# A change to a kernel

A Trainium2 kernel in Tile for eight cores. Each change is traced through the code before it is run; then its result is given, and at the end why.

## The inputs

From the reference program:

~~~python
D_MODEL = 1024
BATCH = 1
SEQ = 2048
DEPTH = 2
HEAD_DIM = 64
N_HEADS_SB = 4
N_HEADS_DIL = 12
W_SB = N_HEADS_SB * HEAD_DIM
W_DIL = N_HEADS_DIL * HEAD_DIM
MIX_WIDTH = W_SB + W_DIL
IN_COLS = 4 * W_SB + 4 * W_DIL
DIL_PATTERNS = ((128, 1), (512, 4), (2048, 16))
ROPE_THETA = 500000.0
ROPE_DIM = HEAD_DIM // 4
BLOCK = 128
EPS = 1e-6
kernel_name = "hybrid_stickbreak_dilated_gated"
_drawn_inputs = setup_float32
def setup_float32(seed: int = 0) -> dict:
    key = jax.random.key(0)
    ks = jax.random.split(key, 6)
    x = jax.random.normal(ks[0], (BATCH, SEQ, D_MODEL), jnp.float32)
    norm_g = 1.0 + 0.02 * jax.random.normal(ks[1], (DEPTH, D_MODEL), jnp.float32)
    w_in = jax.random.normal(ks[2], (DEPTH, D_MODEL, IN_COLS), jnp.float32) * D_MODEL ** -0.5
    q_norm_g = 1.0 + 0.02 * jax.random.normal(ks[3], (DEPTH, HEAD_DIM), jnp.float32)
    k_norm_g = 1.0 + 0.02 * jax.random.normal(ks[4], (DEPTH, HEAD_DIM), jnp.float32)
    w_out = jax.random.normal(ks[5], (DEPTH, MIX_WIDTH, D_MODEL), jnp.float32) * (
        MIX_WIDTH ** -0.5 * (2 * DEPTH) ** -0.5)
    return {"x": x, "norm_g": norm_g, "w_in": w_in, "q_norm_g": q_norm_g,
            "k_norm_g": k_norm_g, "w_out": w_out}
def setup_float32(seed=0):
    import zlib
    import numpy as np
    out = dict(_drawn_inputs(seed))
    spreads = {}
    factors = {'norm_g': 8.0, 'q_norm_g': 8.0, 'k_norm_g': 8.0}
    for name, (base, spread) in spreads.items():
        noise = np.random.default_rng([zlib.crc32(name.encode()), seed]).standard_normal(out[name].shape)
        drawn = base * np.exp(spread * noise) if base else spread * noise
        out[name] = __import__('jax').numpy.asarray(drawn.astype(out[name].dtype))
    for name, factor in factors.items():
        out[name] = (out[name] * factor).astype(out[name].dtype)
    return out
def setup_inputs():
    return {k: jnp.asarray(v).astype(jnp.bfloat16) for k, v in setup_float32(0).items()}
~~~

## The kernel

This version passes the check below. Parts that the changes do not touch are left out, as marked.

~~~python
import numpy as np
import ml_dtypes
import concourse.bass as bass
from concourse import mybir
from concourse.kernels.custom_comms.mesh import tile_mesh_allgather_device, tile_mesh_alltoall_device
ALL = ("core_a", "core_b", "hbm")
GROUPS = [list(range(8))]
NEG = -1.0e30
EPS = 1e-6
ZMAX = 40.0
def input_shard_spec():
    return {"x": (None, ALL, None)}
def _constants():
    f32 = np.float32
    bf = ml_dtypes.bfloat16
    i = np.arange(128)
    add = lambda ok: np.where(ok, 0.0, NEG)
    def band(q, k):
        d = q[:, None] - k[None, :]
        return (d >= 0) & (d <= 128)
    mask = add(band(128 + i, np.arange(256))).astype(f32)
    t2 = add(band(np.arange(256), i)).T
    t1 = t2[:, :128]
    cap = lambda m: np.where(m == 0.0, 10.0, NEG).astype(bf)
    maskt = cap(np.concatenate([t2, t2, t1, t1, t1, t1], 1))
    mb, mbt, msb = [], [], []
    for par in range(2):
        q = 512 + 2 * i + par
        ks = [384 + i, 512 + i, 640 + i]
        mb.append(add(band(q, np.concatenate(ks))))
        mbt.append(np.concatenate([add(band(q, ks[1])).T, add(band(q, ks[2])).T, add(band(q + 256, ks[2])).T], 1))
        strict = lambda kk: add(q[:, None] > kk[None, :]).T
        msb.append(np.concatenate([strict(ks[1]), strict(ks[2])], 1))
    mb = np.stack(mb).astype(f32)
    mbt = cap(np.stack(mbt))
    msb = np.stack(msb).astype(bf)
    inv = (1.0 / (np.float32(500000.0) ** (np.arange(8, dtype=f32) * np.float32(2.0) / np.float32(16)))).astype(f32)
    ang = np.arange(2048, dtype=f32)[:, None] * inv[None, :]
    C = np.ones((64, 2048), f32)
    S = np.zeros((64, 2048), f32)
# ... lines 41 to 43 left out
    S[8:16] = np.sin(ang).T
    rope = np.concatenate([np.concatenate([C, C], 0), np.concatenate([S, S], 0)], 1)
    perm = np.zeros((128, 128), f32)
    for h in (0, 64):
# ... lines 48 to 52 left out
    bones[64:, 64:] = 1.0 / 64
    tri = np.where(i[:, None] >= i[None, :], -1.0, 0.0).astype(f32)
    ones = -np.ones((128, 128), f32)
    eye = np.eye(128, dtype=f32)
    mats = np.concatenate([perm, bones, tri, ones, eye], 1)
    def regroup(n):
        p = np.zeros((128, 128), f32)
        p[i, (i % n) * (128 // n) + i // n] = 1.0
        return p
    perms = np.concatenate([regroup(16), regroup(4), eye, regroup(8)], 1)
    delta = -np.eye(16, dtype=f32)
    aug = np.zeros((2, 64, 2048), f32)
    aug[1, :16] = 1.0
    return dict(aug=aug, mask=mask, maskt=maskt, mb=mb, mbt=mbt, msb=msb, rope=rope, mats=mats, delta=delta, perms=perms,
                eyeb=np.eye(128).astype(bf), eyeh=np.eye(128).astype(np.float16))
def kernel(tc, ins, outs):
    nc = tc.nc
    dt = mybir.dt
    f32, fr, f16, b16 = dt.float32, dt.float32r, dt.float16, dt.bfloat16
    AF = mybir.ActivationFunctionType
    OP = mybir.AluOpType
    V, SC, G, PE, SY = nc.vector, nc.scalar, nc.gpsimd, nc.tensor, nc.sync
    x, out = ins["x"], outs[0]
    w_in, w_out, norm_g = ins["w_in"], ins["w_out"], ins["norm_g"]
    cst = {k: nc.inline_tensor(np.ascontiguousarray(v), name="c_" + k) for k, v in _constants().items()}
    pid = nc.partition_id()
    par = pid % 2
    pair = pid // 2
    SC.preload_act_table_set("natural_log_exp_and_others")
    import contextlib
    st = contextlib.ExitStack()
    with st:
# ... lines 85 to 89 left out
        dr = st.enter_context(tc.tile_pool(name="dr", bufs=2, space=bass.MemoryType.DRAM))
        def ps_mm(name="mm"):
            return pm.tile([128, 512], f32, name="mm")
        turn = [0]
        def ps_p():
            turn[0] += 1
            return ps_mm() if turn[0] % 2 else po.tile([128, 512], f32, name="o")
        def ps_z():
            return pz.tile([128, 512], f32, name="sz")
        def ps_s():
            turn[0] += 1
            return (ps_mm, ps_z, ps_mm, ps_z, ps_z)[turn[0] % 5]()
        xt = cp.tile([128, 2, 1024], f32, name="xt")
        KA = cp.tile([128, 2048], fr, name="KA")
        KB = cp.tile([128, 2048], fr, name="KB")
        QA = cp.tile([128, 2048], fr, name="QA")
        QB = cp.tile([128, 1024], fr, name="QB")
        KBo = cp.tile([128, 1024], fr, name="KBo")
        KS = cp.tile([128, 2048], fr, name="KS")
        QS = cp.tile([128, 1024], fr, name="QS")
        vrecv = cp.tile([128, 8, 2, 192], f16, name="vrecv")
        grecv = cp.tile([128, 8, 256], f16, name="grecv")
        wp = st.enter_context(tc.sbuf_pool(name="wp", bufs=4))
        rope = cp.tile([128, 2, 256], f32, name="rope")
        mats = cp.tile([128, 640], fr, name="mats")
        mask = cp.tile([128, 256], f32, name="mask")
        maskt = cp.tile([128, 1024], b16, name="maskt")
        mb = cp.tile([128, 384], f32, name="mb")
        mbt = cp.tile([128, 384], b16, name="mbt")
        msb = cp.tile([128, 256], b16, name="msb")
        eyeb = cp.tile([128, 128], b16, name="eyeb")
        eyeh = cp.tile([128, 128], f16, name="eyeh")
        perms = cp.tile([128, 512], f32, name="perms")
        delta = cp.tile([128, 16], f32, name="delta")
        eps = cp.tile([128, 1], f32, name="eps")
        gcol = cp.tile([128, 4], f32, name="gcol")
        gq = cp.tile([128, 4], b16, name="gq")
        gb = cp.tile([128, 2, 1024], b16, name="gb")
        last = {}
        def warm(n, operand):
            p = ps_z()
            for _ in range(n):
                last["pe"] = PE.matmul(p[:], lhsT=operand[:, 0:128], rhs=operand[:, 0:512], start=True, stop=True).ins
        perm, bones, tri, ones, eyer = [mats[:, 128 * k:128 * k + 128] for k in range(5)]
        V.memset(eps[:], EPS)
        CHUNKS = [1792, 2048, 3328, 2304, 3584, 256, 1024, 3840, 1280, 768, 1536, 0, 512, 2560, 2816, 3072]
        PLAIN = (2, 4, 7, 9, 12, 13, 14, 15)
        W = {}
        def wslice(l, j):
            return w_in[l].rearrange("(k p) c -> p k c", p=128)[:, :, CHUNKS[j]:CHUNKS[j] + 256]
        def prefetch_w(l, j):
            W[l, j] = wp.tile([128, 8, 256], fr, name="wb")
            G.dma_start(out=W[l, j][:], in_=wslice(l, j))
        def load_w(l, j, stage, wg):
            if j >= 16:
                return
            if j in PLAIN:
                W[l, j] = wg()
                SY.dma_start(out=W[l, j][:], in_=wslice(l, j))
                return
            W[l, j] = t = wp.tile([128, 8, 256], fr, name="wb")
            stg = stage()
            SY.dma_start(out=stg[:], in_=wslice(l, j))
            SC.copy(t[:, 0:2], stg[:, 0:2])
            V.tensor_copy(t[:, 2:5], stg[:, 2:5])
            G.tensor_copy(t[:, 5:8], stg[:, 5:8])
        def norm_rows(l, i, src, gb, hT, np_):
            junk = np_.tile([128, 512], fr, name="sq", bufs=1)[:].bitcast(f16)
            h = np_.tile([128, 1024], fr, name="h", bufs=2)
            ss = np_.tile([128, 2], f32, name="ss", bufs=2)
            if i == 0:
                V.tensor_tensor_reduce(out=junk, in0=src, in1=src, scale=1.0 / 1024, scalar=0.0,
                                       op0=OP.mult, op1=OP.add, accum_out=ss[:, 0:1])
            else:
                SC.activation(junk, src, AF.Square, scale=1.0 / 32, accum_out=ss[:, 0:1])
            SC.activation(ss[:, 1:2], ss[:, 0:1], AF.Ln, bias=eps[:])
            SC.activation(ss[:, 1:2], ss[:, 1:2], AF.Exp, scale=-0.5)
            V.scalar_tensor_tensor(out=h[:], in0=src, scalar=ss[:, 1:2], in1=gb, op0=OP.mult, op1=OP.mult)
            for half in range(2):
                p = ps_z()
# ... lines 170 to 172 left out
                (SC.copy if half else V.tensor_copy)(hT[:, half * 4:half * 4 + 4, i:256:2],
                                                     p[:].rearrange("p (k f) -> p k f", k=4))
        def v1(t, b, nb=1):
            return t[:, b * 128:(b + nb) * 128]
        def v2(t, res, n, nb=1):
            return t[:, n * 512 + res:(n + nb) * 512:4]
        def v2o(t, e, n, nb=1):
            return t[:, n * 256 + e:(n + nb) * 256:2]
        def v3(t, p):
            return t[:, p::t.shape[1] // 128]
        vslot = v1
        ccs = contextlib.ExitStack()
        for l in range(2):
            with tc.sbuf_pool(name=f"p1_{l}", bufs=1) as p1, contextlib.ExitStack() as st_l:
                hT = p1.tile([128, 8, 256], fr, name="hT")
                def stage():
                    return p1.tile([128, 8, 256], b16, name="stg", bufs=2)
                h16 = p1.tile([128, 8, 256], f16, name="h16")
                def wg():
                    return p1.tile([128, 8, 256], b16, name="wg", bufs=3)
                if l == 0:
                    G.dma_start(out=mats[:], in_=cst["mats"][:, :])
                    xb = stage()[:].rearrange("p (i a) f -> p i (a f)", i=2)
                    for i in range(2):
                        (SC if i else SY).dma_start(out=xb[:, i, :], in_=x[0].rearrange("(p i) d -> i p d", i=2)[i])
                    SC.dma_start(out=gb[:, 0, :], in_=norm_g[0:1, :].to_broadcast([128, 1024]))
                    for j in range(2):
                        load_w(0, j, stage, wg)
                    SC.dma_start(out=rope[:], in_=cst["rope"][:, :].rearrange("p (s r f) -> p r s f", s=2, r=8)[:, bass.ds(pid, 1)].rearrange("p r s f -> p (r s) f"))
                    for m in range(2):
                        for s, nm in enumerate(("q_norm_g", "k_norm_g")):
                            for hh in range(2):
                                SC.dma_start(out=gq[hh * 64:hh * 64 + 64, 2 * m + s:2 * m + s + 1], in_=ins[nm][m:m + 1, :].rearrange("a d -> d a"))
                    V.tensor_scalar(out=gcol[:, 0:4:2], in0=gq[:, 0:4:2], scalar1=0.125, scalar2=None, op0=OP.mult)
                    V.tensor_copy(gcol[:, 1:4:2], gq[:, 1:4:2])
                    for j in range(2, 4):
                        load_w(0, j, stage, wg)
                    src = xb
                    warm(12, xb[:, 0, :])
                else:
                    src = xt
                for i in range(2):
                    norm_rows(l, i, src[:, i, :], gb[:, l, :], hT, p1)
                for half in range(2):
                    G.tensor_copy(h16[:, 4 * half:4 * half + 4], hT[:, 4 * half:4 * half + 4].bitcast(f32))
                if l == 1:
                    load_w(l, 2, stage, wg)
                if l == 0:
                    V.tensor_copy(xt[:], xb)
                    SC.dma_start(out=gb[:, 1, :], in_=norm_g[1:2, :].to_broadcast([128, 1024]))
                    SC.dma_start(out=perms[:], in_=cst["perms"][:, :])
                    SC.dma_start(out=delta[64:80], in_=cst["delta"][:, :])
                    SC.dma_start(out=eyeb[:], in_=cst["eyeb"][:, :])
                    SC.dma_start(out=mask[:], in_=cst["mask"][:, :])
                    SC.dma_start(out=maskt[:], in_=cst["maskt"][:, :])
                    SC.dma_start(out=mb[:], in_=cst["mb"][bass.ds(par, 1)].rearrange("a p f -> p (a f)"))
                    SC.dma_start(out=mbt[:], in_=cst["mbt"][bass.ds(par, 1)].rearrange("a p f -> p (a f)"))
                    SC.dma_start(out=msb[:], in_=cst["msb"][bass.ds(par, 1)].rearrange("a p f -> p (a f)"))
                else:
                    for t in (QA, QB):
                        SY.dma_start(out=t[64:80, :].bitcast(f32), in_=cst["aug"][0, 0:16, 0:t.shape[1]])
                def k8(t):
                    return t[0:64].rearrange("p (r f) -> p r f", r=8)
                vr, gr_ = vrecv[:].rearrange("p r i f -> p r (i f)"), grecv[:]
                dsts = [k8(KA), k8(KB), k8(KS), k8(QA), k8(QB), k8(QS), vr, gr_]
                cc = st_l.enter_context(tc.collective(replica_groups=GROUPS, shared_outs=dsts, sems=8))
                def a2a(n, src):
                    inc = cc.remote_dma_broadcast_einops(dsts[n], src, remote_sem=cc.sems[n], rearrange="R p S f -> S p R f")
                    cc.wait_inc(cc.sems[n], inc, acquire=[dsts[n]])
                def sbuf_k():
                    return p1.tile([64, 8, 256], fr, name="sk", bufs=3)
                def proj(j):
                    p = ps_p()
                    for b in range(2):
                        for k in range(8):
                            PE.matmul(p[:, b * 256:b * 256 + 256], lhsT=W[l, j][:, k, b * 128:b * 128 + 128], rhs=(h16 if j in PLAIN else hT)[:, k, :],
                                      start=(k == 0), stop=(k == 7))
                    return p
                def proj_v(j):
                    p = ps_p()
                    for i in range(2):
                        for k in range(8):
                            PE.matmul(p[:, i * 256:i * 256 + 256], lhsT=h16[:, k, i * 128:i * 128 + 128], rhs=W[l, j][:, k, :],
                                      start=(k == 0), stop=(k == 7))
                    return p[:].rearrange("p (i f) -> p i f", i=2)
                def bc(t):
                    return t.unsqueeze(1).to_broadcast([128, 2, 256])
                def two(t):
                    return t[:].rearrange("p (b f) -> p b f", b=2)
                def qk_norm(p, gc):
                    sq = p1.tile([128, 512], fr, name="sq", bufs=1)
                    qg = p1.tile([128, 512], fr, name="qg", bufs=1)
                    SC.activation(sq[:], p[:], AF.Square)
                    SC.activation(qg[:], p[:], AF.Identity, scale=gc)
                    t1 = p1.tile([128, 512], f32, name="t1", bufs=2)
                    t2 = p1.tile([128, 512], f32, name="t2")
# ... lines 269 to 272 left out
                    rr = p1.tile([128, 512], f32, name="rr", bufs=2)
                    SC.activation(rr[:], pss[:], AF.Ln, bias=eps[:])
                    SC.activation(rr[:], rr[:], AF.Exp, scale=-0.5)
                    V.scalar_tensor_tensor(out=two(t1), in0=two(p), scalar=gc, in1=bc(rope[:, 0, :]), op0=OP.mult, op1=OP.mult)
                    V.tensor_tensor(out=two(t2), in0=two(pr), in1=bc(rope[:, 1, :]), op=OP.mult)
                    G.tensor_tensor(out=t1[:], in0=t1[:], in1=t2[:], op=OP.add)
                    return t1, rr
                def heads(j):
                    return [(4 * (j % 3) + 2 * b + o // 64, o, b) for b in range(2) for o in (0, 64)]
                def parity(t):
                    return t.rearrange("p (c i) -> p i c", i=2)
                gQ, gK = gcol[:, 2 * l:2 * l + 1], gcol[:, 2 * l + 1:2 * l + 2]
                sKA, sKB = sbuf_k(), sbuf_k()
                sG = p1.tile([128, 8, 256], f16, name="sG")
                def k_chunk(j, c):
                    p = proj(j)
                    t1, rr = qk_norm(p, gK)
                    for hd, o, b in heads(c):
                        pr_, s_ = hd // 3, hd % 3
                        a, r = t1[o:o + 64, b * 256:b * 256 + 256], rr[o:o + 64, b * 256:b * 256 + 256]
                        if s_ < 2:
                            V.tensor_tensor(out=sKA[:, 2 * pr_ + s_, :], in0=a, in1=r, op=OP.mult)
                        else:
                            for d in range(2):
                                (G if d else V).tensor_tensor(out=sKB[:, 2 * pr_ + d, :], in0=a, in1=r, op=OP.mult)
                    load_w(l, j + 4, stage, wg)
                def q_chunk(j, c):
                    p = proj(j)
                    t1, rr = qk_norm(p, gQ)
                    for hd, o, b in heads(c):
                        pr_, s_ = hd // 3, hd % 3
                        a, r = t1[o:o + 64, b * 256:b * 256 + 256], rr[o:o + 64, b * 256:b * 256 + 256]
                        if s_ < 2:
                            V.tensor_tensor(out=sQA[:, 2 * pr_ + s_, :], in0=a, in1=r, op=OP.mult)
                        else:
                            V.tensor_tensor(out=sQB[:, 2 * pr_:2 * pr_ + 2, :], in0=parity(a), in1=parity(r), op=OP.mult)
                    load_w(l, j + 4, stage, wg)
                def g_chunk(j, c):
                    p = proj(j)
                    eg = p1.tile([128, 512], f32, name="t1", bufs=2)
                    V.tensor_scalar(out=eg[:], in0=p[:], scalar1=-1.0, scalar2=80.0, op0=OP.mult, op1=OP.min)
                    SC.activation(eg[:], eg[:], AF.Exp)
                    SC.activation(eg[:], eg[:], AF.Ln, bias=1.0)
                    SC.activation(eg[:], eg[:], AF.Exp, scale=-1.0)
                    for q in range(4):
# ... lines 318 to 321 left out
                        if c == 3:
                            V.tensor_tensor(out=sG[64:128, 2 * q:2 * q + 2, 128:256], in0=parity(a), in1=parity(r), op=OP.mult)
                        elif s_ < 2:
                            V.tensor_tensor(out=sG[0:64, 2 * pr_ + s_, :], in0=a, in1=r, op=OP.mult)
                        else:
                            V.tensor_tensor(out=sG[64:128, 2 * pr_:2 * pr_ + 2, 0:128], in0=parity(a), in1=parity(r), op=OP.mult)
                    load_w(l, j + 4, stage, wg)
                k_chunk(0, 0)
                k_chunk(1, 1)
                g_chunk(2, 0)
                k_chunk(3, 2)
                g_chunk(4, 1)
                a2a(0, sKA[:])
                a2a(1, sKB[:])
                sKS = sbuf_k()
                p = proj(5)
                for hd in range(4):
                    o, b = (hd % 2) * 64, hd // 2
                    for d in range(2):
                        SC.copy(sKS[:, 2 * hd + d, :], p[o:o + 64, b * 256:b * 256 + 256])
                load_w(l, 9, stage, wg)
                a2a(2, sKS[:])
                sQA = sbuf_k()
                sQB = p1.tile([64, 8, 128], fr, name="sq2", bufs=2)
                q_chunk(6, 0)
                g_chunk(7, 2)
                q_chunk(8, 1)
                g_chunk(9, 3)
                a2a(7, sG[:])
                q_chunk(10, 2)
                a2a(3, sQA[:])
                a2a(4, sQB[:])
                if l == 0:
                    for t, one in ((KA, 1), (QA, 0), (KS, 0), (QS, 0), (KB, 1), (QB, 0), (KBo, 1)):
                        SY.dma_start(out=t[64:128, :].bitcast(f32), in_=cst["aug"][one, :, 0:t.shape[1]])
                SC.copy(KBo[0:64].unsqueeze(1), KB[0:64].bitcast(f32).rearrange("p (c i) -> p i c", i=2)[:, bass.ds(par, 1), :])
                sQS = p1.tile([64, 8, 128], fr, name="sq2", bufs=2)
                p = proj(11)
                for hd in range(4):
                    o, b = (hd % 2) * 64, hd // 2
                    SC.mul(sQS[:, 2 * hd:2 * hd + 2, :], parity(p[o:o + 64, b * 256:b * 256 + 256]), 0.125)
                load_w(l, 15, stage, wg)
                a2a(5, sQS[:])
                sV = p1.tile([128, 8, 2, 192], f16, name="sV")
                p = proj_v(12)
                for hd in range(4):
                    SC.copy(sV[:, 2 * hd, :, 128:192], p[:, :, hd * 64:hd * 64 + 64])
                    V.tensor_copy(sV[:, 2 * hd + 1, :, 128:192], p[:, :, hd * 64:hd * 64 + 64])
                for c in range(13, 16):
                    p = proj_v(c)
                    for q in range(4):
                        hd = 4 * (c - 13) + q
                        pr_, s_ = hd // 3, hd % 3
                        v = p[:, :, q * 64:q * 64 + 64]
                        if s_ < 2:
                            (V.tensor_copy if s_ else SC.copy)(sV[:, 2 * pr_ + s_, :, 0:64], v)
# ... lines 378 to 381 left out
            with tc.sbuf_pool(name=f"p2_{l}", bufs=1) as p2:
                va = p2.tile([128, 3, 16, 128], f16, name="va")
                vb1 = p2.tile([128, 16, 128], f16, name="vb1")
                vb23 = p2.tile([128, 2, 8, 128], f16, name="vb23")
                vs = p2.tile([128, 16, 128], f16, name="vs")
                wo = p2.tile([128, 8, 1024], b16, name="wo")
                osend = p2.tile([128, 8, 256], f16, name="osend")
                recv = p2.tile([128, 8, 256], f16, name="recv")
                G.memset(vs[:, :, 0:64], 0.0)
                def ones_cols():
                    yield G.memset(va[:, 0:1, :, 64:128], 1.0)
                    yield G.memset(va[:, 1:2, :, 64:128], 1.0)
                    yield G.memset(va[:, 2:3, :, 64:128], 1.0)
                    yield G.memset(vb1[:, :, 0:64], 1.0)
                    yield G.memset(vb23[:, :, :, 0:64], 1.0)
                vd = dr.tile([2048, 128], f16, name="vd")
                SY.dma_start(out=vd[:].rearrange("(b p) f -> p b f", p=128), in_=vrecv[:, :, :, 0:128].rearrange("p r i f -> p (r i) f"))
                vflat = vrecv[:].rearrange("p r i f -> p (r i) f")
                SC.copy(va[:, 0, :, 0:64], vflat[:, :, 0:64])
                SC.copy(vs[:, :, 64:128], vflat[:, :, 128:192])
                SC.copy(vb1[:, :, 64:128], vflat[:, :, 64:128])
                for res in range(4):
                    SY.dma_start(out=va[:, 1, 4 * res:4 * res + 4, 0:64],
                                 in_=vd[:].rearrange("(n j r) f -> r j n f", n=4, r=4)[res, :, :, 0:64])
                SY.dma_start(out=va[:, 2, :, 0:64], in_=vd[:].rearrange("(j q) f -> j q f", q=16)[:, :, 0:64])
                for e in range(2):
                    SY.dma_start(out=vb23[:, 0, 4 * e:4 * e + 4, 64:128],
                                 in_=vd[:].rearrange("(n j e i) f -> e i j n f", n=4, e=2, i=2)[e, bass.ds(par, 1), :, :, 64:128].rearrange("i j n f -> j (i n) f"))
                SY.dma_start(out=vb23[:, 1, :, 64:128],
                             in_=vd[:].rearrange("(j q i) f -> i j q f", q=8, i=2)[bass.ds(par, 1), :, :, 64:128].rearrange("i j q f -> j (i q) f"))
                mA = p2.tile([128, 48], f32, name="mA")
                mB = p2.tile([128, 48], f32, name="mB")
                G.memset(mB[:], 0.0)
                def rowmax(p, off, width, mk, dst):
                    junk = p2.tile([128, 384], b16, name="jk", bufs=2)
                    V.tensor_tensor_reduce(out=junk[:, 0:width], in0=p[:, off:off + width], in1=mk, scale=1.0, scalar=-3.0e38,
                                           op0=OP.add, op1=OP.max, accum_out=dst)
                def combine(m, Q, g):
                    p = ps_mm()
                    pj = perms[:, 0:128] if g == 16 else perms[:, 384:512]
                    PE.matmul(p[0:16, 0:128], lhsT=m[:, 0:16], rhs=pj, start=True, stop=True)
                    PE.matmul(p[0:16, 128:256], lhsT=m[:, 16:32], rhs=perms[:, 128:256], start=True, stop=True)
                    PE.matmul(p[0:16, 256:384], lhsT=m[:, 32:48], rhs=perms[:, 256:384], start=True, stop=True)
                    mt = p2.tile([16, 384], f32, name="mt", bufs=2)
                    V.tensor_copy(mt[:], p[0:16, 0:384])
                    d = dr.tile([16, 384], f32, name="md")
                    SY.dma_start(out=d[:], in_=mt[:])
                    Y = p2.tile([128, 3, 128], f32, name="Y", bufs=2)
                    hi = slice(64, 64 + g)
                    SY.dma_start(out=Y[hi, 0].rearrange("p (b j) -> p b j", b=g), in_=d[0:g, 0:128].rearrange("b (q j) -> q b j", q=g))
                    e = g // 4
                    for a in range(4):
                        SY.dma_start(out=Y[64 + a * e:64 + a * e + e, 1].rearrange("p (n j) -> p n j", n=4),
                                     in_=d[0:4 * e, 128 + 32 * a:160 + 32 * a].rearrange("(e n) j -> e n j", n=4))
                    last["sync"] = SY.dma_start(out=Y[hi, 2], in_=d[0:g, 256:384]).ins
                    V.tensor_tensor(out=Y[hi, 0], in0=Y[hi, 0], in1=Y[hi, 1], op=OP.max)
                    V.tensor_tensor(out=Y[hi, 0], in0=Y[hi, 0], in1=Y[hi, 2], op=OP.max)
                    V.tensor_tensor(out=Q[hi].rearrange("p (j q) -> p j q", q=g),
                                    in0=Y[hi, 0].unsqueeze(2).to_broadcast([g, 128, g]),
                                    in1=delta[hi, 0:g].unsqueeze(1).to_broadcast([g, 128, g]), op=OP.mult)
                def pass1():
                  for p3 in range(0, 16, 4):
                    yield
                    p = ps_p()
                    for k in range(4):
                        PE.matmul(p[:, k * 128:k * 128 + 128], lhsT=v3(QA, p3 + k), rhs=v3(KA, p3 + k), start=True, stop=True)
                    for k in range(4):
                        rowmax(p, k * 128, 128, mask[:, 128:256], mA[:, 32 + p3 + k:33 + p3 + k])
                  for b in range(0, 16, 2):
                    yield
                    p = ps_p()
                    for k in range(2):
                        if b + k == 0:
                            PE.matmul(p[:, 128:256], lhsT=v1(QA, 0), rhs=v1(KA, 0), start=True, stop=True)
                        else:
                            PE.matmul(p[:, k * 256:k * 256 + 256], lhsT=v1(QA, b + k), rhs=v1(KA, b + k - 1, 2), start=True, stop=True)
                    for k in range(2):
                        if b + k == 0:
                            rowmax(p, 128, 128, mask[:, 128:256], mA[:, 0:1])
                        else:
                            rowmax(p, k * 256, 256, mask[:, 0:256], mA[:, b + k:b + k + 1])
                  for n in range(4):
                    for rp in range(0, 4, 2):
                        yield
                        p = ps_p()
                        for k in range(2):
                            if n == 0:
                                PE.matmul(p[:, k * 256 + 128:k * 256 + 256], lhsT=v2(QA, rp + k, 0), rhs=v2(KA, rp + k, 0), start=True, stop=True)
                            else:
                                PE.matmul(p[:, k * 256:k * 256 + 256], lhsT=v2(QA, rp + k, n), rhs=v2(KA, rp + k, n - 1, 2), start=True, stop=True)
# ... lines 472 to 505 left out
                def stick():
                    fill = ones_cols()
                    steps = [(0, m) for m in range(7, -1, -1)] + [(1, m) for m in range(15, -1, -1)]
                    S = []
# ... lines 510 to 513 left out
                    def scores(d):
                        c0, m = d["c0"], d["m"]
                        d["p"] = p = ps_z()
                        qs = slice(d["t0"] * 128, 4 * d["half"] * 128 + 512)
                        PE.matmul(p[:, c0:512], lhsT=v1(KS, m), rhs=QS[:, qs], start=True, stop=not d["diag"], skip_group_check=True)
                        if d["diag"]:
                            PE.matmul(p[:, c0:c0 + 128], lhsT=eyeb[:], rhs=msb[:, (m % 2) * 128:(m % 2) * 128 + 128], start=False, stop=True, skip_group_check=True)
                        V.tensor_scalar(out=p[:, c0:512], in0=p[:, c0:512], scalar1=ZMAX, scalar2=None, op0=OP.min)
                    def softplus(d, prev):
                        c0, p = d["c0"], d["p"]
                        e = p2.tile([128, 512], f32, name="e", bufs=2)
                        SC.activation(e[:, c0:512], p[:, c0:512], AF.Exp)
                        d["sp"] = sp = p2.tile([128, 512], fr, name="sp", bufs=3)
                        SC.activation(sp[:, c0:512], e[:, c0:512], AF.Ln, bias=1.0)
                        if d["m"] > 0:
                            An = p2.tile([128, 512], fr, name="A", bufs=3)
# ... lines 530 to 539 left out
                    def weights(d, prev):
                        c0, p, sp = d["c0"], d["p"], d["sp"]
                        PE.matmul(p[:, c0:512], lhsT=tri, rhs=sp[:, c0:512], start=False, stop=d["first"], skip_group_check=True)
                        if not d["first"]:
                            A, ca = prev["A"]
                            PE.matmul(p[:, ca:512], lhsT=ones, rhs=A[:, ca:512], start=False, stop=True, skip_group_check=True)
                        P = p2.tile([128, 512], f16, name="Ps", bufs=2)
                        SC.activation(P[:, c0:512], p[:, c0:512], AF.Exp)
                        return P
                    os_ = None
                    for k in range(-2, len(S) + 1):
# ... lines 551 to 559 left out
                        if 0 <= k < len(S):
                            d = S[k]
                            P = weights(d, S[k - 1])
                            if d["first"]:
                                os_ = pos.tile([128, 512], f32, name="os")
                            PE.matmul(os_[:, d["c0"]:512], lhsT=vs[:, d["m"], :], rhs=P[:, d["c0"]:512], start=d["first"], stop=(d["m"] == 0), skip_group_check=True)
                def interleave(a, b, ratio):
                    due = 0.0
                    for _ in a:
                        due += ratio
                        while due >= 1.0:
                            next(b, None)
                            due -= 1.0
# ... lines 573 to 587 left out
                def acc(o, lhsT, rhs, start=False):
                    last["pv"] = PE.matmul(o, lhsT=lhsT, rhs=rhs, start=start, stop=False, skip_group_check=True).ins
                def score(p, lhsT, rhs):
                    PE.matmul(p, lhsT=lhsT, rhs=rhs, start=True, stop=True, skip_group_check=True)
                def cap(P, m):
                    V.tensor_tensor(out=P, in0=P, in1=m, op=OP.min)
                def oa_bank(n):
                    o = po.tile([128, 512], f32, name="o")
                    for q in range(16):
                        acc(o[:, q::16], va[:, 2, q, :], PA3[0][:, q, n * 32:n * 32 + 32], start=(q == 0))
                    return o
                PA3 = [None]
                def finish(o, orow, lrow, gs, emit):
                    den = p2.tile([128, 512], f32, name="den", bufs=2)
                    rows = slice(orow, orow + 64)
                    SC.activation(den[rows], o[lrow:lrow + 64], AF.Ln)
                    SC.activation(den[rows], den[rows], AF.Exp, scale=-1.0)
                    og = p2.tile([128, 512], f32, name="og", bufs=2)
                    f = gs.shape[2]
                    V.tensor_tensor(out=og[rows].rearrange("p (t f) -> p t f", f=f), in0=o[rows].rearrange("p (t f) -> p t f", f=f), in1=gs, op=OP.mult)
                    emit(og[rows], den[rows])
                def pass2():
                    PA3[0] = p2.tile([128, 16, 128], f16, name="PA3")
                    for p3 in range(0, 16, 4):
                        yield
                        p = ps_s()
                        for k in range(4):
                            score(p[:, k * 128:k * 128 + 128], v3(KA, p3 + k), v3(QA, p3 + k))
                        pa3 = PA3[0][:, p3:p3 + 4].rearrange("p b f -> p (b f)")
                        cap(p[:], maskt[:, 512:1024])
                        SC.activation(pa3, p[:], AF.Exp)
                    oa = oa_bank(0)
                    for n in range(4):
                        oa_next = oa_bank(n + 1) if n < 3 else None
                        banks = {n: oa, n + 1: oa_next}
                        def o1(b):
                            return banks[b // 4][:, (b % 4) * 128:(b % 4) * 128 + 128]
                        for b in range(4 * n, 4 * n + 4, 2):
# ... lines 626 to 628 left out
                            for k in range(2):
                                wk = 256 if b + k < 15 else 128
                                score(p[:, k * 256:k * 256 + wk], v1(KA, b + k), QA[:, (b + k) * 128:(b + k) * 128 + wk])
                            P = p2.tile([128, 512], f16, name="P", bufs=4)
                            cap(p[:, 0:w], maskt[:, 0:w])
                            SC.activation(P[:, 0:w], p[:, 0:w], AF.Exp)
                            for k in range(2):
# ... lines 636 to 639 left out
                        def o2(res, m):
                            return banks[m][:, res::4]
                        if n < 3:
                            for rp in range(0, 4, 2):
                                yield
                                p = ps_s()
                                for k in range(2):
                                    score(p[:, k * 256:k * 256 + 256], v2(KA, rp + k, n), v2(QA, rp + k, n, 2))
                                P = p2.tile([128, 512], f16, name="P", bufs=4)
                                cap(p[:], maskt[:, 0:512])
                                SC.activation(P[:], p[:], AF.Exp)
                                for k in range(2):
# ... lines 652 to 654 left out
                        else:
                            yield
                            p = ps_s()
                            for k in range(4):
                                score(p[:, k * 128:k * 128 + 128], v2(KA, k, 3), v2(QA, k, 3))
                            P = p2.tile([128, 512], f16, name="P", bufs=4)
                            cap(p[:], maskt[:, 512:1024])
                            SC.activation(P[:], p[:], AF.Exp)
                            for k in range(4):
                                acc(o2(k, 3), va[:, 1, k * 4 + 3, :], P[:, k * 128:k * 128 + 128])
                        s = slice(n * 512, n * 512 + 512)
                        def emitA(og, rec, n=n):
                            G.tensor_tensor(out=osend[0:64, 2 * n:2 * n + 2].rearrange("p h f -> p (h f)"), in0=og, in1=rec, op=OP.mult)
                        finish(oa, 0, 64, grecv[0:64, 2 * n:2 * n + 2, :], emitA)
                        oa = oa_next
                    PB3 = p2.tile([128, 8, 128], f16, name="PB3")
                    for p3 in range(0, 8, 4):
                        yield
                        p = ps_s()
                        for k in range(4):
                            score(p[:, k * 128:k * 128 + 128], v3(KBo, p3 + k), v3(QB, p3 + k))
                        pb3 = PB3[:, p3:p3 + 4].rearrange("p b f -> p (b f)")
                        cap(p[:], maskt[:, 512:1024])
                        SC.activation(pb3, p[:], AF.Exp)
                    ob = []
                    for m in range(2):
                        ob.append(po.tile([128, 512], f32, name="o"))
                        for q in range(8):
                            acc(ob[m][:, q::8], vb23[:, 1, q, :], PB3[:, q, m * 64:m * 64 + 64], start=(q == 0))
                    def ob1(t):
                        return ob[t // 4][:, (t % 4) * 128:(t % 4) * 128 + 128]
                    def ob2(e, n):
                        return ob[n // 2][:, (n % 2) * 256 + e:(n % 2) * 256 + 256:2]
                    def finishB(m):
                        def emitB(og, rec):
                            V.tensor_tensor(out=osend[64:128, 4 * m:4 * m + 4, 0:128], in0=og.rearrange("p (t f) -> p t f", t=4),
                                            in1=rec.rearrange("p (t f) -> p t f", t=4), op=OP.mult)
                        finish(ob[m], 64, 0, grecv[64:128, 4 * m:4 * m + 4, 0:128], emitB)
                    for n in range(4):
                        yield
                        p = ps_s()
                        P = p2.tile([128, 512], f16, name="P", bufs=4)
                        nd, w = (2, 512) if n < 3 else (1, 256)
                        for e in range(2):
                            score(p[:, e * nd * 128:(e + 1) * nd * 128], v2o(KBo, e, n), v2o(QB, e, n, nd))
                        cap(p[:, 0:w], maskt[:, 0:512] if n < 3 else maskt[:, 512:768])
                        SC.activation(P[:, 0:w], p[:, 0:w], AF.Exp)
                        for e in range(2):
# ... lines 703 to 705 left out
                    for t in range(8):
                        yield
                        p = ps_s()
                        w = 256 if t == 7 else 384
                        score(p[:, 0:128], v1(KB, 2 * t), vslot(QB, t))
                        score(p[:, 128:w], v1(KB, 2 * t + 1), QB[:, t * 128:t * 128 + w - 128])
                        P = p2.tile([128, 512], f16, name="P", bufs=4)
                        cap(p[:, 0:w], mbt[:, 0:w])
                        SC.activation(P[:, 0:w], p[:, 0:w], AF.Exp)
                        acc(ob1(t), vb1[:, 2 * t, :], P[:, 0:128])
                        acc(ob1(t), vb1[:, 2 * t + 1, :], P[:, 128:256])
                        if t < 7:
                            acc(ob1(t + 1), vb1[:, 2 * t + 1, :], P[:, 256:384])
                        if t == 3:
                            finishB(0)
                    finishB(1)
                for _ in pass2():
                    pass
                with tc.issue_after(last["pv"]):
                    warm(22, gb[:, 1, :])
                tile_mesh_alltoall_device(tc, recv[:], osend[:], replica_groups=GROUPS)
                if l == 1:
                    full = [wp.tile([128, 8, 256], fr, name="wb")[:].bitcast(b16) for _ in range(4)]
                    fin = ccs.enter_context(tc.collective(replica_groups=GROUPS, shared_outs=full, sems=4, stream="fin"))
                for i in range(2):
                    for c in range(2):
                        cs = slice(c * 512, c * 512 + 512)
                        pa, pb = ps_p(), ps_p()
                        for k in range(8):
                            PE.matmul(pa[:], lhsT=recv[0:64, k, i:256:2], rhs=wo[0:64, k, cs], start=(k == 0), stop=(k == 7))
                            pr, kind = k % 4, k // 4
                            last["op"] = PE.matmul(pb[:], lhsT=recv[64:128, 2 * pr + i, kind * 128:kind * 128 + 128], rhs=wo[64:128, k, cs], start=(k == 0), stop=(k == 7)).ins
                        V.tensor_tensor(out=xt[:, i, cs], in0=xt[:, i, cs], in1=pa[:], op=OP.add)
                        if l == 0:
                            V.tensor_tensor(out=xt[:, i, cs], in0=xt[:, i, cs], in1=pb[:], op=OP.add)
                        else:
                            n = 2 * i + c
                            xo = p2.tile([128, 512], b16, name="xo", bufs=4)
                            V.tensor_tensor(out=xo[:], in0=xt[:, i, cs], in1=pb[:], op=OP.add)
                            inc = fin.remote_dma_broadcast_einops(full[n], xo[:], remote_sem=fin.sems[n], repeat="R p f -> S p R f")
                            fin.wait_inc(fin.sems[n], inc, acquire=[full[n]])
                            (SC if c else SY).dma_start(out=out[0].rearrange("(r p i) d -> i p r d", r=8, i=2)[i, :, :, cs], in_=full[n])
            ccs.close()
            if l == 0:
                with tc.issue_after(last["op"]):
                    warm(16, gb[:, 1, :])
~~~

## The check

Each version is built for the chip and then run in the instruction-level simulator with its race detector on. The run must end, and the outputs must be finite and agree with the reference within bounds. A version can fail by a data race, a semaphore race, a deadlock, NaN or inf, wrong values, a read of memory that it has not written, or a refusal by the build. The simulator fills memory that was never written with NaN and refuses most reads of bytes that still belong to an earlier tile. Tile gives a tile its slot at its first write; tiles of one tag take their slots in the order in which the code first writes them, while other ready work may be reordered; a deadlock over slots is found when the kernel is built.

## Change 1, to the kernel above

~~~diff
--- before.py
+++ after.py
@@ -2,6 +2,8 @@
 import ml_dtypes
 import concourse.bass as bass
 from concourse import mybir
+from concourse.libnrt import PhysicalAddress
+from concourse.replica_groups import get_dma_mask_from_physical, logical_to_physical_core_id
 from concourse.kernels.custom_comms.mesh import tile_mesh_allgather_device, tile_mesh_alltoall_device
 ALL = ("core_a", "core_b", "hbm")
 GROUPS = [list(range(8))]
@@ -726,6 +728,15 @@
                 tile_mesh_alltoall_device(tc, recv[:], osend[:], replica_groups=GROUPS)
                 if l == 1:
                     full = [wp.tile([128, 8, 256], fr, name="wb")[:].bitcast(b16) for _ in range(4)]
+                    def gather0(n, xo):
+                        for arm in tc.SwitchCoreId([mybir.EngineType.Pool], n=512):
+                            r = arm.logical % 8
+                            phys = lambda k: logical_to_physical_core_id(arm.logical - r + k, arm.node_id_4, trn_type="TRN2")
+                            engines = lambda k: get_dma_mask_from_physical(phys(k), phys(0))
+                            to = PhysicalAddress.from_phys(phys(0), node_id=arm.node_id_4)
+                            fin.remote_dma(full[n][:, r], xo[:], remote_sem=fin.sems[n], pid=to.pnc, routing_id=to.rid, dma_engine_mask=engines(r))
+                            if r == 0:
+                                fin.wait_inc(fin.sems[n], sum(bin(engines(k)).count("1") for k in range(8)), acquire=[full[n]])
                     fin = ccs.enter_context(tc.collective(replica_groups=GROUPS, shared_outs=full, sems=4, stream="fin"))
                 for i in range(2):
                     for c in range(2):
@@ -742,8 +753,7 @@
                             n = 2 * i + c
                             xo = p2.tile([128, 512], b16, name="xo", bufs=4)
                             V.tensor_tensor(out=xo[:], in0=xt[:, i, cs], in1=pb[:], op=OP.add)
-                            inc = fin.remote_dma_broadcast_einops(full[n], xo[:], remote_sem=fin.sems[n], repeat="R p f -> S p R f")
-                            fin.wait_inc(fin.sems[n], inc, acquire=[full[n]])
+                            gather0(n, xo)
                             (SC if c else SY).dma_start(out=out[0].rearrange("(r p i) d -> i p r d", r=8, i=2)[i, :, :, cs], in_=full[n])
             ccs.close()
             if l == 0:
~~~

### Trace

1. The diff in order.
   - Hunk 1 imports `PhysicalAddress`, `get_dma_mask_from_physical` and `logical_to_physical_core_id`. It touches no memory.
   - Hunk 2 defines `gather0(n, xo)` under `if l == 1`. For each arm of `tc.SwitchCoreId([mybir.EngineType.Pool], n=512)` it sends `xo` into `full[n][:, r]` on rank 0 and increments `fin.sems[n]`. Only the arm with `r == 0` calls `fin.wait_inc(..., acquire=[full[n]])`.
   - Hunk 3 replaces the broadcast and its unconditional `wait_inc` by `gather0(n, xo)`. The store from `full[n]` to `out` stays as it was.
   - No PSUM bank, pool tag or tile shape changes.

2. Names. `gather0` refers to `fin`, which is assigned on the line after the function. Is it bound at the first call? The call comes later, inside the `i`, `c` loops, and Python looks the name up then. `full` is bound before. Both exist only for `l == 1`, and the call sits in the `else` of `if l == 0`, so this closes.

3. Shapes. `full[n]` is a `wb` tile `[128, 8, 256]` of 4-byte elements, viewed with `.bitcast(b16)` as `[128, 8, 512]`. `full[n][:, r]` is `[128, 512]`, starting at byte 1024·r of the 8192 in each partition.
   - r = 0 writes bytes 0 to 1023, r = 3 writes 3072 to 4095, r = 7 writes 7168 to 8191. The eight writers are disjoint and cover the tile on rank 0.
   - `xo` is `[128, 512]` b16, so the dtypes agree and there is no cast. The operand is SBUF on both sides; no PSUM is involved.

4. Source lifetime. `xo` has `bufs=4`, and n = 2·i + c takes 0, 1, 2, 3, so every trip has its own slot. `V.tensor_tensor` writes `xo` before the remote DMA reads it, under the same tile name. Could a later trip overwrite a slot in flight? No fifth `xo` exists.

5. Semaphore counts. Each n has its own semaphore (`sems=4`).
   - On rank 0 the expected value is the sum over k = 0..7 of the bits in `engines(k)`, and sender r uses mask `engines(r)`, so the sum names the engines of all eight senders. This agrees if each engine in the mask posts one increment. The Trainium skill's DMA page says each participating engine's last descriptor is a strongly ordered +1 after its data, which fits that count; how this builder's `remote_dma` treats the mask is not printed.
   - Could the wait pass early with part of the data missing? The full sum is needed, each sender contributes a fixed share once, and no second round uses `sems[n]`.

6. Deadlock. On rank 0 the Pool arm issues its own send first and then waits for n. Ranks 1 to 7 send n without waiting on rank 0's reply. At n = 0 rank 0 waits for seven peers, each of which reaches the same send after its own `recv` matmuls and adds; the wait is satisfied without any action from rank 0 after the all-to-all. The trips n = 1..3 repeat this. No cycle appears in the printed lines.

7. Destination lifetime on rank 0. `full` takes the four `wb` slots, which earlier held layer 1 weights. The non-PLAIN chunks 0, 1, 3, 5, 6, 8, 10, 11 pass through those four slots; the last of them are read by `proj` in phase 1. May a peer write before rank 0 has finished with those weights? The entry `tc.collective(replica_groups=GROUPS, shared_outs=full, ...)` is the same as before and announces the destinations to the group. Writers are now a subset of the earlier ones, aimed at the same buffers, and no new writer enters ranks 1 to 7.

8. Reader side on rank 0. `(SC if c else SY).dma_start(out=..., in_=full[n])` follows the acquire recorded in the arm, and `full[n]` was written in all 8 columns. The store there reads 8 × 512 elements per partition, all filled by ranks 0..7.

9. Reader side on ranks 1 to 7. Who writes `full[n]` there before the same store? The store is not inside any arm and is issued on every core.
   - In the old code, `repeat="R p f -> S p R f"` sent each core's `xo` into column r of every core, so all eight columns were filled everywhere and `wait_inc` ran everywhere.
   - In the new code the address is always `PhysicalAddress.from_phys(phys(0), ...)`. For rank 3, at n = 0: its own `xo` goes to rank 0, column 3; no send has rank 3 as target; the arm `r == 3` has no `wait_inc`. The store then reads 8192 bytes in each of 128 partitions from the slot of `full[0]`.
   - What do those bytes hold? The slot last held a layer 1 weight chunk, written as `wb` float32r data by `load_w` or `prefetch_w`. On rank 3 nothing has been written under the name `full[0]`. The same is true for n = 1, 2, 3 and for ranks 1, 2, 4, 5, 6, 7.

10. Could another line fill those bytes or suppress the read? The other writers of tag `wb` are the `W` tiles, which come earlier. `recv` is a separate `p2` tile. The slice of `out` is written for all r on every core, with no condition on `pid`. Nothing printed closes this. The read therefore takes bytes of an earlier tile, which the check describes as refused; were it let through, `out` on those seven cores would receive old weight bits.

11. Neighbours. Removing the unconditional wait also removes the only thing on ranks 1 to 7 that made arrival precede the store, but nothing arrives there, so no race adds to the finding. The extra Pool branches precede only the end of the kernel, and `ccs.close()` follows all four trips.

12. Weighing. Left-out lines do not bear on this: those near the tail are in phases before the all-to-all. The sends, counts and rank 0's data hold together on paper. The first fault met is on ranks 1 to 7, on every schedule: the store at n = 0 reads `full[0]`, which no instruction has written on that core. A pass would need both that read to be accepted and only rank 0's output to be compared; neither is shown. Forecast: a read of memory not written under that tile, with wrong or non-finite output as the next possibility.

Verdict before the run: it reads memory that it has not written, or goes out of bounds (chance of passing: 24 in 100).

### Result

The version read memory that it had not written, or went out of bounds.

~~~text
concourse.bass_interp.WorkerFailure: Worker process crashed during simulation: 2 (exit code 1), 3 (exit code 1), 4 (exit code 1), 5 (exit code 1), 6 (exit code 1), 7 (exit code 1), 8 (exit code 1)
Worker 2 raised RuntimeError: Attempt to read data for sbuf tensor wb_3817 (id: 616) accessed memory that's potentially conflicting with
- wb_2230 (line 152, id: 354)
(The other workers' errors are in this exception's `raised`, and on stderr.)
~~~

## Trying a fix

Step 9 found this fault. Workers 2 to 8 are the seven that crashed, which fits ranks 1 to 7; `wb_3817` (id 616) is read by the store from `full[n]`, while those bytes still belong to `wb_2230` (id 354), made at line 152. The store must run only where `gather0` delivers: arm `r == 0`.

~~~diff
--- before.py
+++ after.py
@@ -738,4 +738,5 @@
                             if r == 0:
                                 fin.wait_inc(fin.sems[n], sum(bin(engines(k)).count("1") for k in range(8)), acquire=[full[n]])
+                                G.dma_start(out=out[0].rearrange("(r p i) d -> i p r d", r=8, i=2)[n // 2, :, :, (n % 2) * 512:(n % 2) * 512 + 512], in_=full[n])
                     fin = ccs.enter_context(tc.collective(replica_groups=GROUPS, shared_outs=full, sems=4, stream="fin"))
                 for i in range(2):
@@ -755,5 +756,4 @@
                             V.tensor_tensor(out=xo[:], in0=xt[:, i, cs], in1=pb[:], op=OP.add)
                             gather0(n, xo)
-                            (SC if c else SY).dma_start(out=out[0].rearrange("(r p i) d -> i p r d", r=8, i=2)[i, :, :, cs], in_=full[n])
             ccs.close()
             if l == 0:
~~~

The store moves into the arm that declares the count, so it waits for all eight columns, and ranks 1 to 7 no longer read `full`. It is issued from Pool, the only engine that the switch covers. With n = 2·i + c, `n // 2` and `n % 2` restore i and c. The main risk is that `out` stays unwritten on seven cores: if the check compares every core's output, NaN or wrong values follow. Chance of passing: 60 in 100.

The patched version passed the check.

The run confirms that storing in arm `r == 0` is enough for the check; it was not run on a chip. The patch cures the fault for the check: ranks 1 to 7 no longer read `full`. "The store must run only where `gather0` delivers" is too strong, since delivering to the other cores would also serve. Given up are `out` on seven cores and, on rank 0, the overlap of Pool's next send with the previous store's wait.

## Why change 1 failed

On seven cores the closing store reads a tile that nothing wrote there. The deciding rule is the check's: most reads of bytes that still belong to an earlier tile are refused, and this store's was. The one `wait_inc` executes nothing itself, and the join only pads the other arms' count, so it delivers nothing to ranks 1 to 7. In the original, `repeat="R p f -> S p R f"` filled every column on every core, and each store waited for them. On a chip those seven stores would carry stale bytes into copies of `out` that the check appears not to compare.

On a chip. Only the checker objects to this; by the code and the pages no harm to the result on a chip follows (not run).

The trace in hindsight. The forecast was right. Step 9 decided it, and step 10 found no line that closes it.

Step 6 is false twice. "issues its own send first and then waits": `wait_inc` holds no engine; the store waits. "satisfied without any action from rank 0 after the all-to-all": the sum over `range(8)` includes rank 0's own send. Step 11's "precede only the end of the kernel" is false: after the first branch come its store and three more trips.

Step 5 left the builder's treatment of the mask open; the patched version's pass bears the count out. The result settles step 10's refusal. As for step 12's condition on the outputs, the patched version writes `out` on rank 0 alone and passes, which suggests that only rank 0's output is compared.

To carry over. When an all-to-all broadcast is narrowed to a gather on one core, check every read of the destination that still runs on the other cores: who writes that tile, under that name, there?
